# A change to a kernel

A Trainium2 kernel in raw Bass. Each change is traced through the code before it is run; then its result is given, and at the end why.

## The inputs

From the reference program:

~~~python
D_MODEL = 1024
BATCH = 1
SEQ = 256
DEPTH = 2
RET_HEADS = 4
RET_DK = 64
RET_DV = 128
RET_CHUNK = 128
RET_THETA = 10000.0
DSA_HEADS = 8
DSA_KV_HEADS = 2
DSA_DH = 64
DSA_ROT = DSA_DH // 4
ROPE_THETA = 500000.0
IDX_HEADS = 4
IDX_DH = 64
IDX_ROT = IDX_DH // 4
TOPK_MAX = 256
Q_BLOCK = 128
GLA_HEADS = 4
GLA_DK = 64
GLA_DV = 128
GLA_RANK = 16
GLA_TAU = 16.0
GLA_CHUNK = 64
N_BRANCH = 3
RMS_EPS = 1e-6
RET_W = RET_HEADS * RET_DV
DSA_W = DSA_HEADS * DSA_DH
GLA_W = GLA_HEADS * GLA_DV
IN_WIDTH = sum(w for _, w in IN_SPLITS)
CTX_LEN = 256
GRID_W = 64
ROPE_BASE = 10000.0
NORM_EPS = 1e-6
NEG_INF = -1e30
A_HEADS = 8
A_KV_HEADS = 2
A_HEAD_DIM = 64
A_WIDTH = A_HEADS * A_HEAD_DIM
A_KV_WIDTH = A_KV_HEADS * A_HEAD_DIM
WINDOW = 128
A_BLOCK = 128
B_GROUPS = 8
B_WIDTH = D_MODEL // 2
B_GROUP_DIM = B_WIDTH // B_GROUPS
CHUNK = 128
EVEN_MIX = A_WIDTH + B_WIDTH
EVEN_IN = A_WIDTH + 2 * A_KV_WIDTH + 2 * B_WIDTH + EVEN_MIX
C_HEADS = 16
C_NOPE = 64
C_ROPE = 32
C_V = 64
def setup_inputs(seed=0):
    out = dict(first_inputs(seed))
    for name, value in second_inputs(seed + 1).items():
        if name != "x":
            out[name + "_2"] = value
    return out
def setup_inputs(seed=0):
    import zlib
    import numpy as np
    out = dict(_drawn_inputs(seed))
    spreads = {}
    factors = {'pre_norm': 5.281,
     'post_norm': 8.0,
     'gla_w_lr': 8.0,
     'gla_b_lr': 8.0,
     'w_br_dsa': 3.219,
     'ctx_2': 3.865,
     'norm_g_2': 4.465,
     'b_ada_2': 4.242,
     'sink0_2': 8.0,
     'gm_ln_g_2': 8.0,
     'gm_ln_b_2': 8.0,
     'gm_bs_2': 8.0,
     'q_norm_2': 8.0,
     'w_qb_2': 2.836,
     'kv_norm_2': 8.0}
    for name, (base, spread) in spreads.items():
        noise = np.random.default_rng([zlib.crc32(name.encode()), seed]).standard_normal(out[name].shape)
        drawn = base * np.exp(spread * noise) if base else spread * noise
        out[name] = __import__('jax').numpy.asarray(drawn.astype(out[name].dtype))
    for name, factor in factors.items():
        out[name] = (out[name] * factor).astype(out[name].dtype)
    return out
~~~

## The kernel

This version passes the check below. Parts that the changes do not touch are left out, as marked.

~~~python
from contextlib import ExitStack
import numpy as np
import concourse.bass as bass
from concourse import mybir
from concourse.alu_op_type import AluOpType as ALU
F32 = mybir.dt.float32
F32R = mybir.dt.float32r
I32 = mybir.dt.int32
U8 = mybir.dt.uint8
ACT = mybir.ActivationFunctionType
AX = mybir.AxisListType.X
P = 128
D = 1024
KD = D // P
S = 256
TT = S // P
CT = 256 // P
# ... lines 18 to 22 left out
RING = 3
SLOT = 4096
# ... lines 25 to 52 left out
NT = TT + CT
# ... lines 54 to 62 left out
E_WIDE = ("e_g0", "e_g1", "e_o0", "e_o1")
# ... lines 64 to 76 left out
MLA_HEADS, MLA_QK, MLA_NOPE, MLA_V = 16, 96, 64, 64
# ... lines 78 to 97 left out
class Units:
    def __init__(self, units, before=None):
        self.start = dict(before.end) if before else {b: 0 for b in range(8)}
        self.at, self.per = {}, {b: 0 for b in range(8)}
        for name, bank in units:
# ... lines 103 to 106 left out
    def count(self, name):
        bank, n = self.at[name]
# ... lines 109 to 157 left out
def units_of_layer_e():
    n = [0, 0]
    def turn():
        n[0] += 1
        return 2 + (n[0] - 1) % 6
# ... lines 163 to 198 left out
def units_of_layer_o():
    n = [4, 0]
    def turn():
        n[0] += 1
        return 2 + (n[0] - 1) % 6
# ... lines 204 to 206 left out
    u = [(f"xT{t}{h}", turn()) for t in range(2) for h in range(2)]
    for name in O_STEPS:
        u += [(f"{name}{h}", turn()) for h in range(2)] if name[0] == "x" else [(name, proj())]
    u += [("adah4", proj()), ("o_g00", proj()), ("o_g01", proj())]
    u += [("kvT", turn()), ("kpT", turn())]
    u += [(f"on{h}", turn()) for h in range(MLA_HEADS)]
    u += [(f"ov{t}{h}", turn()) for t in range(NT) for h in range(2)]
    u += [("qaT", turn())]
    u += [(f"oqb{t}{c}", turn()) for t in range(TT) for c in range(3)]
    u += [(f"o_g1{t}", proj()) for t in range(TT)]
    u += [(f"oqT{j}", turn()) for j in range(8)] + [("adah5", proj())]
    for p in range(MLA_HEADS + 3):
        if 2 <= p < MLA_HEADS + 2:
            u += [(f"mp{2 * p - 4}", 6), (f"mp{2 * p - 3}", 7)]
        if p < MLA_HEADS:
            b = (4, 0)[p % 2]
            u += [(f"ml{2 * p}", b), (f"ml{2 * p + 1}", b + 1)]
        if p == 0:
# ... lines 225 to 231 stand in the diff
    with ctx:
        def sem(name):
            return ctx.enter_context(nc.semaphore(name))
        def pool_of(stack):
            return lambda name, shape, dt=F32: stack.enter_context(nc.sbuf_tensor(name, shape, dt))
        def first_of(name, shape, dt=F32):
            with ExitStack() as own:
                return own.enter_context(nc.sbuf_tensor(name, shape, dt))
        sb = pool_of(ctx)
        bank = [ctx.enter_context(nc.psum_tensor(f"bank{b}", [P, 512], F32)) for b in range(8)]
        ring_low = first_of("ring_low", [P, RING, SLOT], F32R)
        ring = sb("ring", [P, RING, SLOT])
        X = first_of("X", [P, TT + CT, D])
        sb("x_rows", [P, TT, D])
        xhi1 = sb("xhi1", [P, KD, S], F32R)
# ... lines 247 to 260 left out
        y_high = first_of("y_high", [P, KD, S], F32R)
# ... lines 262 to 266 left out
        hT = sb1("hT", [P, KD, S])
        L = sb1("L", [P, 2, 512])
        PT = sb1("PT", [P, 2, 512])
        xlo1 = sb1("xlo1", [P, KD, S], F32R)
        merge_high = first_of("merge_high", [P, KD, 512], F32R)
# ... lines 272 to 290 left out
        turn = sb1("turn", [P, TT, 40])
# ... lines 292 to 296 left out
        out_high = first_of("out_high", [P, 2, KD, 512], F32R)
        qiT = sb1("qiT", [P, 2, S])
        kiT = sb1("kiT", [P, S])
        qdT = sb1("qdT", [P, 4, S])
        kdT = sb1("kdT", [P, 2, S])
        qrT = sb1("qrT", [P, 2, S])
        krT = sb1("krT", [P, 2, S])
        gqT = sb1("gqT", [P, 2, S])
        gkT = sb1("gkT", [P, 2, S])
        bcum = sb1("bcum", [P, 2, S])
        KL = sb1("KL", [P, 2, 2, S])
# ... lines 308 to 313 left out
        aT = sb1("aT", [RANK, S])
# ... lines 315 to 331 left out
        reset = kc[:, K_RESET:K_RESET + 256]
        freq = col[:, C_FREQ:C_FREQ + 40]
        posi = col[:, C_POS:C_POS + TT].bitcast(I32)
        sel = col[:, C_SEL:C_SEL + PICK]
        one.close()
        two = ExitStack()
        sb2 = pool_of(two)
# ... lines 339 to 344 stand in the diff
        PT2 = LP[:, 4:8, :]
        PT3 = LP[:, 4:12, :].rearrange("p (h b) (t c) -> p h (b t) c", h=4, t=4).rearrange("p h (b t) c -> p h b t c", b=NT)
        xhi = sb2("xhi", [P, KD, NT * P], F32R)
        wide = sb2("wide", [P, KD, 512], F32R)
        gbr = sb2("gbr", [P, 2, D])
        hsc2 = sb2("hsc2", [P, 2, KD])
        hsh2 = sb2("hsh2", [P, 2, KD])
        st2 = sb2("st2", [P, 64])
# ... lines 353 to 360 left out
        wide_late = first_of("wide_late", [P, KD, 512], F32R)
# ... lines 362 to 369 left out
        ert = sbe("ert", [P, 4, 320])
        lay_e.close()
        sbo = pool_of(lay_o)
        okT = sbo("okT", [MLA_QK, MLA_HEADS, NT * P])
        oqT = sbo("oqT", [MLA_QK, MLA_HEADS, S])
        ova = sbo("ova", [P, NT, D])
# ... lines 376 to 381 stand in the diff
        L2e, PT2e = hT2[:, 0:4, :], hT2[:, 4:8, :]
        e_tmp = [eu[:, 2 + i, :] for i in range(2)]
        msum3 = [L2[:, m, :] for m in range(2)]
        e_rot = kk[:, K_EROT:K_EROT + 128].rearrange("p (q t c) -> p q t c", q=2, t=TT)
        o_rot = kk[:, K_OROT:K_OROT + 64].rearrange("p (q t c) -> p q t c", q=2, t=TT)
        near = kk[:, K_NEAR:K_NEAR + 1024].rearrange("p (t c) -> p t c", t=TT)
# ... lines 388 to 391 left out
        otmp = Y2[:].rearrange("p t d -> p (t d)")[:, TT * 1536:TT * 1536 + 512]
# ... lines 393 to 395 left out
        kvT, kpe = X[:, TT, 0:NT * P], X[0:MLA_QK, TT, NT * P:2 * NT * P]
        oqa = X[:, TT + 1, 0:TT * 256].rearrange("p (t c) -> p t c", t=TT)
        qaT = X[:, TT + 1, 512:512 + 2 * S].rearrange("p (k s) -> p k s", k=2)
# ... lines 399 to 404 left out
        def event(name):
            if name not in E_:
                E_[name] = sem(name)
            return E_[name]
# ... lines 409 to 417 left out
        PLAIN = [(l, m) for l in range(DEPTH) for m in range(MERGES) if not summed_on_pe(l, m)]
        SUMS1 = len(PLAIN)
        def sum_number(l, m):
            return PLAIN.index((l, m)) + 1
        def chunk2(name):
            return [n for n, _, _ in CH2].index(name)
        SLOT2 = {name: (BASE2 + at) % RING for name, _, at in CH2}
# ... lines 425 to 427 left out
        def arrived1(eng, name, l):
            p = SLOT1[name]
            at = [n for n, _ in CH1].index(name)
            eng.wait_ge(slot_full[p], 16 * (BEFORE1[p] + l * PER1[p] + sum(SLOT1[n] == p for n, _ in CH1[:at + 1])))
        def previous1(name):
            at = [n for n, _ in CH1].index(name)
            return [n for n, _ in CH1[:at] if SLOT1[n] == SLOT1[name]][-1:]
        def landed_count(name):
            return BEFORE2[SLOT2[name]] + sum(SLOT2[n] == SLOT2[name] for n, _, _ in CH2[:chunk2(name) + 1])
        def arrived2(eng, name):
            eng.wait_ge(slot_full[SLOT2[name]], 16 * landed_count(name))
        def previous(name):
            return [n for n, _, _ in CH2[:chunk2(name)] if SLOT2[n] == SLOT2[name]][-1:]
# ... lines 441 to 445 left out
        def out_piece(h, i):
            slot = SLOT1[f"out{h}"]
            c = slice(i * 1024, (i + 1) * 1024)
            return (ring[:, slot, c], out_high[:, h, 2 * i:2 * i + 2, :].rearrange("p k c -> p (k c)"), ring_low[:, slot, c])
        SPLIT1 = {name: q + 1 for q, (name, _, _) in enumerate(PIECES1)}
        ENDS1 = sorted(SPLIT1.values())
        INNER1 = len(PIECES1) - len(ENDS1)
        def piece1(q):
            name, i, _ = PIECES1[q]
            return name, i, ring[:, SLOT1[name], i * PIECE:(i + 1) * PIECE]
        def merge_piece(m, i):
            slot = SLOT1[f"merge{m}"]
            c = slice(i * 1024, (i + 1) * 1024)
            return ring[:, slot, c], merge_high[:, 2 * i:2 * i + 2, :].rearrange("p k c -> p (k c)"), ring_low[:, slot, c]
# ... lines 460 to 470 left out
        def piece(q):
            name, i = E_SPLIT[q // SPLIT_PIECES], q % SPLIT_PIECES
            c = slice(i * 1024, (i + 1) * 1024)
            return name, i, ring[:, SLOT2[name], c], ring_low[:, SLOT2[name], c]
        def wide_piece(j, i):
            c = slice(i * 1024, (i + 1) * 1024)
# ... lines 477 to 482 stand in the diff
            else:
                eng.wait_ge(event("piece_used"), q - q // SPLIT_PIECES + 1)
        def last1(c):
            name = c
            if name == "idx":
                return "idx1"
# ... lines 489 to 497 left out
        def filled(eng, u, name):
            b, n = u.count(name)
            eng.wait_ge(bank_full[b], n + 1)
            return bank[b]
        def emptied(eng, u, name):
            b, n = u.count(name)
            eng.wait_ge(bank_free[b], n + 2)
# ... lines 505 to 510 left out
        def _(sp):
            def load(n, slot, width):
                sp.dma_start(ring[:, slot, 0:width], weights[n][:, 0:width]).then_inc(slot_full[slot], 16)
            sp.dma_start(col[:], cols).then_inc(event("col_in"), 16)
            for c in range(RING):
                load(c, c, CH0[c][1])
                if c == 1:
                    sp.dma_start(X[:, 0:TT, :], x.rearrange("(t p) d -> p t d", p=P)).then_inc(event("x_in"), 16)
# ... lines 519 to 521 left out
            for l in range(DEPTH):
                for c, (name, width) in enumerate(CH1):
# ... lines 524 to 527 left out
                    for old in previous1(name):
                        if old in SPLIT1:
                            sp.wait_ge(event("lo1_ready"), l * len(PIECES1) + SPLIT1[old])
                        elif old.startswith("ada") and not summed_on_pe(l, int(old[3])):
                            sp.wait_ge(event("ada_sum"), sum_number(l, int(old[3])))
                        else:
                            filled(sp, lay1[l], last1(old))
                    slot = SLOT1[name]
                    sp.dma_start(ring[:, slot, 0:width],
                                 weights[l * len(CH1) + (len(CH0) + c)][:, 0:width]).then_inc(slot_full[slot], 16)
# ... lines 538 to 543 left out
            sp.dma_start(X[:, TT:NT, :], context.rearrange("(t p) d -> p t d", p=P)).then_inc(event("ctx_in"), 16)
            for c, (name, width, _) in enumerate(CH2):
                if c < RING:
                    filled(sp, lay1[-1], ("out00", "out10", "out11")[c])
                for old in previous(name):
                    if old.startswith("adah"):
                        sp.wait_ge(event("ada_sum"), SUMS1 + int(old[4]) - 3)
# ... lines 551 to 558 left out
            for t in range(TT):
                sp.wait_ge(event("out_ready"), t + 1)
                sp.dma_start(out[0, t * P:(t + 1) * P, :], Y2[:, t, :]).then_inc(stored, 16)
# ... lines 562 to 565 left out
        def _(pe):
            def begin(u, name):
                b, n = u.count(name)
                pe.wait_ge(bank_free[b], n + 1)
                return bank[b]
            def done(u, name, ins):
                ins.then_inc(bank_full[u.at[name][0]], 1)
# ... lines 573 to 587 left out
            def ada_summed(u, name, rows, count):
                pe.wait_ge(event("ada_sum"), count)
# ... lines 590 to 610 left out
            def project_split(name, l, part=None):
                for q, (n, i, width) in enumerate(PIECES1):
# ... lines 613 to 619 left out
                    for t in range(TT):
                        o = bank[lay1[l].at[f"{name}{t}"][0]]
                        for j in range(rows):
                            k = i * rows + j
                            hi, low = xhi1[:, k, t * P:(t + 1) * P], xlo1[:, k, t * P:(t + 1) * P]
# ... lines 625 to 656 left out
            for l in range(DEPTH):
# ... lines 658 to 661 left out
                slot = landed("idx")
# ... lines 663 to 680 left out
                slot = landed("gla_qk")
# ... lines 682 to 815 left out
                def merge_half(m, t):
                    for i in (2 * t, 2 * t + 1):
                        pe.wait_ge(event("merge_low"), merge_count(l, m, i))
                        for r in range(TT):
                            o = begin(u, f"merge{m}{r}") if i == 0 else bank[u.at[f"merge{m}{r}"][0]]
                            for k in (2 * i, 2 * i + 1):
                                hi, low = xhi1[:, k, r * P:(r + 1) * P], xlo1[:, k, r * P:(r + 1) * P]
                                whole, rest = merge_high[:, k, :], ring_low[:, SLOT1[f"merge{m}"], k * 512:(k + 1) * 512]
# ... lines 824 to 854 left out
                for name in ("ret_g", "dsa_g", "gla_g") + tuple(f"merge{m}" for m in range(MERGES)):
                    split = name[0:5] == "merge" and int(name[5]) >= SPLIT_FROM[l]
                    slot = None if name in SPLIT1 or split else landed(name)
# ... lines 858 to 872 left out
                for b, name in enumerate(("retT", "dsaT", "glaT")):
                    slot = landed(f"br{b}")
# ... lines 875 to 894 left out
                slots = [landed("out0"), landed("out1")]
                for t in range(TT):
                    for h in range(2):
                        emptied(pe, u, f"yT{t}{h}")
                    for h in range(2):
                        ps = begin(u, f"out{t}{h}")
                        for k in range(KD):
# ... lines 902 to 909 left out
                            hi, low = y_high[:, k, t * P:(t + 1) * P], xlo1[:, k, t * P:(t + 1) * P]
                            whole, rest = out_high[:, h, k, :], ring_low[:, slots[h], k * 512:(k + 1) * 512]
# ... lines 912 to 914 left out
            def landed2(name):
                arrived2(pe, name)
                return SLOT2[name]
            def project_wide(u, name, j, t):
                ps = begin(u, name)
                for k in range(KD):
                    if k % 2 == 0:
                        pe.wait_ge(event("wide_low"), 4 * j + k // 2 + 1)
                    hi, low = xhi[:, k, t * P:(t + 1) * P], xlo[:, k, t * P:(t + 1) * P]
                    whole = wide_late if j == len(E_WIDE) - 1 else wide
                    rest = ring_low[:, SLOT2[E_WIDE[j]], k * 512:(k + 1) * 512]
# ... lines 926 to 928 left out
            def project2(u, name, slot, t, width):
                ps = begin(u, name)
                for k in range(KD):
                    mm = pe.matmul(ps[:, 0:width], hT2[:, k, t * P:(t + 1) * P],
                                   ring[:, slot, k * width:(k + 1) * width], start=(k == 0), stop=(k == KD - 1))
                done(u, name, mm)
# ... lines 935 to 944 left out
            slot = landed2("e_kv")
# ... lines 946 to 950 left out
            for q in range(len(E_SPLIT) * SPLIT_PIECES):
# ... lines 952 to 957 left out
                for n, t in enumerate(E_ORDER):
# ... lines 959 to 963 left out
                    for k in range(2 * i, 2 * i + 2):
                        at = slice((k % 2) * 512, (k % 2) * 512 + 512)
                        hi, lo_ = xhi[:, k, t * P:(t + 1) * P], xlo[:, k, t * P:(t + 1) * P]
                        whole, rest = whi[:, q % 2, at], piece(q)[3][:, at]
# ... lines 968 to 1029 left out
            for g in range(E_STEPS):
# ... lines 1031 to 1056 left out
                if g == 4:
                    slot = landed2("e_ws")
# ... lines 1059 to 1085 left out
            def gates_turned(n):
                slot = landed2(f"o_g{n}")
# ... lines 1088 to 1103 left out
            slot = landed2("o_kvb")
# ... lines 1105 to 1108 left out
            for t in range(NT):
                for h in range(2):
                    ps = begin(u, f"ov{t}{h}")
                    done(u, f"ov{t}{h}", pe.matmul(ps[:, :], kvT[:, t * P:(t + 1) * P],
                                                   ring[:, slot, D + h * 512:D + h * 512 + 512], start=True, stop=True))
# ... lines 1114 to 1117 left out
            slot = landed2("o_qb")
            for t in range(TT):
                for c in range(3):
                    ps = begin(u, f"oqb{t}{c}")
                    for k in range(2):
                        mm = pe.matmul(ps[:, :], qaT[:, k, t * P:(t + 1) * P],
                                       ring[:, slot, k * 1536 + c * 512:k * 1536 + c * 512 + 512],
# ... lines 1125 to 1132 left out
            ada_summed(u, "adah5", msum3[1], SUMS1 + 2)
            for j in range(8):
                emptied(pe, u, f"oqT{j}")
            for h in range(MLA_HEADS):
# ... lines 1137 to 1145 left out
            def o_values(j):
                for i in range(4 * j, 4 * j + 4):
                    emptied(pe, u, f"mp{i}")
                ps = begin(u, f"mo{j}")
                for b in range(NT):
                    for r in range(2):
                        h = 2 * j + r
# ... lines 1153 to 1159 stand in the diff
                if p < MLA_HEADS:
                    for i in (2 * p, 2 * p + 1):
                        t, h = O_UNITS[i]
                        ps = begin(u, f"ml{i}")
                        done(u, f"ml{i}", pe.matmul(ps[:, :], oqT[:, h, t * P:(t + 1) * P], okT[:, h, :], start=True, stop=True))
                if p == 0:
# ... lines 1166 to 1177 stand in the diff
            def step(ins):
                steps[0] += 1
                ins.then_inc(event("act_step"), 1)
            def settle():
                act.wait_ge(event("act_step"), steps[0])
            act.dma_start(ident[:], ident_in).then_inc(event("x_in"), 16)
# ... lines 1184 to 1187 left out
            def copy_out(u, name, dst, func=ACT.Copy, scale=1.0):
# ... lines 1189 to 1191 left out
            def ada_out(u, name, rows, last=None):
                if last:
                    filled(act, u, last)
                copy_out(u, "s_" + name, rows)
            def norm_x1(l, t):
                act.wait_ge(event("x_ready"), l * TT + (t + 1))
                act.activation(Y[:, t, :], X[:, t, :], ACT.Square, accum_out=st[:, t:t + 1]).then_inc(event("x_ssq"), 1)
# ... lines 1199 to 1209 left out
            def norm_x2(n, order, parts, part, signal, counts):
                c = slice(*parts[part])
                for i in range(*parts[part]):
# ... lines 1213 to 1215 left out
                    act.activation(Y2[:, t, :], X[:, t, :], ACT.Square, accum_out=st2[:, i:i + 1]).then_inc(event("h2_ssq"), 1)
                act.wait_ge(event("h2_var"), 2 * n + part + 1)
                act.activation(st2[:, 8:12][:, c], st2[:, 4:8][:, c], ACT.Sqrt).then_inc(event("h2_std"), 1)
# ... lines 1219 to 1229 left out
            for l in range(DEPTH):
# ... lines 1231 to 1246 left out
                def high(first, last):
                    for q in range(first, last):
# ... lines 1249 to 1253 left out
                        act.activation(whi1[:, q % BUFFERS, :], w, ACT.Copy).then_inc(event("hi1_ready"), 1)
                for t in range(TT):
# ... lines 1256 to 1258 left out
                    act.activation(xhi1[:, :, c], hT[:, :, c], ACT.Copy).then_inc(event("xhi1_ready"), 1)
# ... lines 1260 to 1316 left out
                def head_sums(kind, o, at):
                    for t in range(TT):
                        ps = filled(act, u, f"{o}{t}")
                        for h in range(4):
                            settle()
                            ins = act.activation(junk[:], ps[:, h * P:(h + 1) * P], ACT.Square,
                                                 accum_out=st[:, at + 4 * t + h:at + 4 * t + h + 1])
# ... lines 1324 to 1329 left out
                def merge_halves_high(g):
# ... lines 1331 to 1341 left out
                    for i in (2 * t, 2 * t + 1):
                        w, whole, _ = merge_piece(m, i)
                        act.activation(whole, w, ACT.Copy).then_inc(event("merge_high"), 1)
# ... lines 1345 to 1393 left out
                for h in range(2):
                    arrived1(act, f"out{h}", l)
                    for i in range(4):
                        w, whole, _ = out_piece(h, i)
                        act.activation(whole, w, ACT.Copy).then_inc(event("out_high"), 1)
                for t in range(TT):
                    for h in range(2):
                        ps = filled(act, u, f"yT{t}{h}")
                        act.activation(y_high[:, 4 * h:4 * h + 4, t * P:(t + 1) * P], ps[:, :].rearrange("p (k c) -> p k c", k=4),
                                       ACT.Copy).then_inc(event("y_high_ready"), 1)
                    for h in range(2) if t == 0 else ():
                        copy_out(u, f"gb{h}", gpb[:, h * 512:(h + 1) * 512])
                for t in range(TT):
                    for h in range(2):
# ... lines 1408 to 1411 left out
                        act.activation(L[:, 0, :], ps[:, :], ACT.Square, accum_out=st[:, 72 + 2 * t + h:73 + 2 * t + h]).then_inc(event("o_ssq"), 1)
# ... lines 1413 to 1427 left out
            def rows_high(t):
                emptied(act, u, f"xT{t}0")
                emptied(act, u, f"xT{t}1")
                act.activation(xhi[:, :, t * P:(t + 1) * P], hT2[:, :, t * P:(t + 1) * P], ACT.Copy).then_inc(event("xhi_ready"), 1)
# ... lines 1432 to 1436 left out
            def split_high(q):
                name, i, w, _ = piece(q)
# ... lines 1439 to 1442 left out
                act.activation(whi[:, q % 2, :], w, ACT.Copy).then_inc(event("hi_ready"), 1)
            def wide_high(j, i):
# ... lines 1445 to 1451 left out
                w, whole, _ = wide_piece(j, i)
                act.activation(whole, w, ACT.Copy).then_inc(event("wide_high"), 1)
            def mixed_high(t):
                for h in range(2):
                    ps = filled(act, u, f"eyT{t}{h}")
                    act.activation(xhi[:, 4 * h:4 * h + 4, t * P:(t + 1) * P], ps[:, :].rearrange("p (k c) -> p k c", k=4),
                                   ACT.Copy).then_inc(event("yhi_ready"), 1)
# ... lines 1459 to 1493 left out
            for t in range(NT):
                act.wait_ge(event("ln_c"), t + 1)
                act.activation(PT2e[:, t, :], evv[:, t, :], ACT.Square, accum_out=st2[:, 16 + t:17 + t]).then_inc(event("ln_ssq"), 1)
            act.wait_ge(event("ln_var"), 1)
            act.activation(st2[:, 24:28], st2[:, 20:24], ACT.Sqrt).then_inc(event("ln_std"), 1)
            for g in range(E_STEPS):
# ... lines 1500 to 1512 left out
                if g < 12:
                    for i in (2 * g, 2 * g + 1):
                        t, heads = E_UNITS[i]
                        act.wait_ge(event("e_max"), i + 1)
                        if t < TT:
                            h = heads[0]
                            act.activation(L2e[:, i % 4, :], L2e[:, i % 4, :], ACT.Exp, bias=mx2[:, t, h:h + 1],
                                           accum_out=sm2[:, t, h:h + 1]).then_inc(event("e_exp"), 1)
# ... lines 1521 to 1552 left out
            for t in range(NT):
                emptied(act, u, f"o_kv{t}")
                act.activation(PT2[:, t, 0:P], okv[:, t, 0:P], ACT.Square, accum_out=st2[:, 32 + t:33 + t]).then_inc(event("o_ssq2"), 1)
            for t in range(TT):
                emptied(act, u, f"o_q{t}")
                act.activation(PT2[:, t, 256:512], oqa[:, t, :], ACT.Square, accum_out=st2[:, 36 + t:37 + t]).then_inc(event("o_ssq2"), 1)
            act.wait_ge(event("o_var2"), 1)
            act.activation(st2[:, 48:54], st2[:, 40:46], ACT.Sqrt).then_inc(event("o_std2"), 1)
# ... lines 1561 to 1563 left out
            copy_rows(u, "kvT", kvT, ps[:, :], ACT.Copy, scale=col[:, C_KVN:C_KVN + 1])
            ps = filled(act, u, "kpT")
            copy_rows(u, "kpT", kpe[64:96, :], ps[64:96, :])
            for h in range(0, MLA_HEADS, 2):
# ... lines 1568 to 1572 left out
            step(act.activation(qaT[:, 0, :], ps[:, 0:S], ACT.Copy, scale=col[:, C_QN:C_QN + 1]))
            copy_rows(u, "qaT", qaT[:, 1, :], ps[:, S:2 * S], ACT.Copy, scale=col[:, C_QN + 1:C_QN + 2])
            for t in range(TT):
                for c in (0, 2):
                    copy_out(u, f"oqb{t}{c}", q2[:, t, c * 512:(c + 1) * 512])
            for t in range(TT):
                emptied(act, u, f"o_g0{t}")
            act.activation(og[:, 0:4, :], og[:, 0:4, :], ACT.Silu).then_inc(event("osilu"), 1)
            for j in range(2):
                copy_out(u, f"o_g1{j}", og[:, 4 + 2 * j:6 + 2 * j, :], func=ACT.Silu)
            for j in range(0, 8, 2):
# ... lines 1584 to 1591 stand in the diff
                if p < MLA_HEADS:
                    for i in (2 * p, 2 * p + 1):
                        t, h = O_UNITS[i]
                        act.wait_ge(event("o_max"), i + 1)
                        ps = filled(act, u, f"ml{i}")
                        copy_rows(u, f"ml{i}", L2[:, i % 4, :], ps[:, :], ACT.Exp, bias=mx2[:, t, h:h + 1],
                                  accum_out=sm2[:, t, h:h + 1])
# ... lines 1599 to 1604 stand in the diff
                act.wait_ge(event("f_var"), t + 1)
                act.activation(st2[:, 8 + t:9 + t], st2[:, 4 + t:5 + t], ACT.Sqrt).then_inc(event("f_std"), 1)
        @block.gpsimd
        def _(pool):
            steps = [0]
            def step(ins):
                steps[0] += 1
                ins.then_inc(event("pool_step"), 1)
            def settle():
                pool.wait_ge(event("pool_step"), steps[0])
            whole = ti[:, 0, :].rearrange("p (t c) -> p t c", t=TT)
# ... lines 1616 to 1621 left out
            for dst, quarter in ((sinT, 0.0), (cosT, 0.25)):
                step(pool.tensor_scalar(turn[:], ang[:], 1.0 / (2 * np.pi), quarter, ALU.mult, ALU.add))
                settle()
                step(pool.tensor_scalar(turn[:], turn[:], ROUND, None, ALU.add))
                settle()
                step(pool.tensor_scalar(turn[:], turn[:], -ROUND, None, ALU.add))
                settle()
                for n, part in enumerate(TWO_PI):
                    if n > 0:
                        settle()
                    step(pool.tensor_scalar(whole, turn[:], part, None, ALU.mult))
                    settle()
                    step(pool.tensor_tensor(dst[:], ang[:] if n == 0 else dst[:], whole, ALU.subtract))
# ... lines 1635 to 1641 left out
            for l in range(DEPTH):
                u = lay1[l]
                def rotate(v, half, f0, heads):
# ... lines 1645 to 1648 left out
                    for q, (a, b) in enumerate(((x1, c), (x2, s), (x2, c), (x1, s))):
                        step(pool.tensor_tensor(T[q], a, b, ALU.mult))
                    settle()
                    step(pool.tensor_tensor(x1, T[0], T[1], ALU.subtract))
# ... lines 1653 to 1713 left out
            pool.tensor_copy(okT[64:96], kpe[64:96, :].unsqueeze(1).broadcast_to([32, MLA_HEADS, NT * P])).then_inc(event("okT_ready"), 1)
# ... lines 1715 to 1727 left out
        def _(dve):
# ... lines 1729 to 1747 left out
            def mod_sum(slot, rows, v):
                for k in range(KD):
# ... lines 1750 to 1752 left out
                    else:
                        settle()
                        ins = dve.scalar_tensor_tensor(rows, w, cst[:, k, v:v + 1], rows, ALU.mult, ALU.add)
                        if k == KD - 1:
                            ins.then_inc(event("ada_sum"), 1)
# ... lines 1758 to 1764 left out
            for b in (2, 3, 0, 1, 4, 5, 6, 7):
                dve.memset(bank[b][:, :], 0.0).then_inc(bank_free[b], 1)
# ... lines 1767 to 1769 left out
            def norm_x1(l, t):
# ... lines 1771 to 1775 left out
                dve.tensor_scalar(Y[:, t, :], X[:, t, :], st[:, 6 + t:7 + t], None, ALU.mult).then_inc(event("xn_ready"), 1)
# ... lines 1777 to 1798 left out
            def norm_x2(n, order, parts, part):
                first, last = parts[part]
                dve.wait_ge(event("h2_ssq"), NT * n + last)
# ... lines 1802 to 1806 left out
                for i in range(first, last):
                    t = order[i]
                    dve.tensor_scalar(Y2[:, t, :], X[:, t, :], st2[:, 28 + i:29 + i], None, ALU.mult).then_inc(event("h2_ready"), 1)
# ... lines 1810 to 1819 left out
            for l in range(DEPTH):
# ... lines 1821 to 1832 left out
                def low(first, last):
                    for q in range(first, last):
                        dve.wait_ge(event("hi1_ready"), l * len(PIECES1) + (q + 1))
                        dve.tensor_tensor(wlo1[:, q % BUFFERS, :], piece1(q)[2], whi1[:, q % BUFFERS, :],
                                          ALU.subtract).then_inc(event("lo1_ready"), 1)
                for t in range(TT):
                    dve.wait_ge(event("xhi1_ready"), l * TT + (t + 1))
                    c = slice(t * P, (t + 1) * P)
                    dve.tensor_tensor(xlo1[:, :, c], hT[:, :, c], xhi1[:, :, c], ALU.subtract).then_inc(event("xlo1_ready"), 1)
# ... lines 1842 to 1860 left out
                def scores(t, pieces):
                    n = P * (t + 1)
                    first = 0 if t == 0 else P
# ... lines 1864 to 1889 left out
                dve.tensor_scalar(Z[:, 1, :], ps[:, S:2 * S], lay[:, 17:18], None, ALU.add).then_inc(free(u, "z"), 1)
# ... lines 1891 to 1947 left out
                def gla_take(i):
                    kind = LEVELS[i]
                    for r in range(2):
                        ps = filled(dve, u, f"g{i}_{r}")
                        if kind == "cross":
                            dve.tensor_copy(AT[:, r, 2], ps[:, 0:2 * P].rearrange("p (j c) -> p j c", j=2)).then_inc(free(u, f"g{i}_{r}"), 1)
# ... lines 1954 to 1962 left out
                        ins.then_inc(free(u, f"g{i}_{r}"), 1)
# ... lines 1964 to 1993 left out
                for name in ("ret_g", "dsa_g", "gla_g") + tuple(f"merge{m}" for m in range(MERGES)):
                    for t in range(TT):
                        if name in SPLIT1:
                            low(40 + 4 * g, min(44 + 4 * g, len(PIECES1)))
                        if next_half(l, g):
                            m, half = next_half(l, g)
                            for i in (2 * half, 2 * half + 1):
                                w, whole, rest = merge_piece(m, i)
                                dve.wait_ge(event("merge_high"), merge_count(l, m, i))
                                dve.tensor_tensor(rest, w, whole, ALU.subtract).then_inc(event("merge_low"), 1)
# ... lines 2004 to 2011 left out
                        for i in (g - 5, g - 4) if g in (5, 7, 9) else ():
                            tq, heads = DSA_UNITS[i]
                            n, nh = P * (tq + 1), len(heads)
                            first = 0 if tq == 0 else P
# ... lines 2016 to 2048 left out
                def out_rest(h):
                    for i in range(4):
                        w, whole, rest = out_piece(h, i)
                        dve.wait_ge(event("out_high"), 8 * l + 4 * h + i + 1)
                        dve.tensor_tensor(rest, w, whole, ALU.subtract).then_inc(event("out_low"), 1)
# ... lines 2054 to 2084 left out
                for t in range(TT):
                    for h in range(2):
# ... lines 2087 to 2089 left out
                        dve.tensor_tensor(xlo1[:, 4 * h:4 * h + 4, c], ps[:, :].rearrange("p (k c) -> p k c", k=4),
                                          y_high[:, 4 * h:4 * h + 4, c], ALU.subtract).then_inc(free(u, f"yT{t}{h}"), 1)
                out_rest(1)
                for t in range(TT):
# ... lines 2094 to 2108 left out
                    dve.scalar_tensor_tensor(X[:, t, :], Y[:, t, :], st[:, 8 + t:9 + t], X[:, t, :], ALU.mult, ALU.add).then_inc(event("x_ready"), 1)
# ... lines 2110 to 2138 left out
            def rows_low(i):
                dve.wait_ge(event("xhi_ready"), i + 1)
                c = slice(E_ORDER[i] * P, (E_ORDER[i] + 1) * P)
                dve.tensor_tensor(xlo[:, :, c], hT2[:, :, c], xhi[:, :, c], ALU.subtract).then_inc(event("xlo_ready"), 1)
            def split_low(q):
                _, _, w, rest = piece(q)
                dve.wait_ge(event("hi_ready"), q + 1)
                dve.tensor_tensor(rest, w, whi[:, q % 2, :], ALU.subtract).then_inc(event("lo_ready"), 1)
            def wide_low(j, i):
                dve.wait_ge(event("wide_high"), 4 * j + i + 1)
                w, whole, rest = wide_piece(j, i)
                dve.tensor_tensor(rest, w, whole, ALU.subtract).then_inc(event("wide_low"), 1)
# ... lines 2151 to 2166 left out
            for t in range(NT):
# ... lines 2168 to 2170 left out
                dve.tensor_scalar(evv[:, t, :], evv[:, t, :], st2[:, 12 + t:13 + t], None, ALU.subtract).then_inc(event("ln_c"), 1)
            dve.wait_ge(event("ln_ssq"), NT)
            dve.tensor_scalar(st2[:, 20:24], st2[:, 16:20], 1.0 / 512, EPS, ALU.mult, ALU.add).then_inc(event("ln_var"), 1)
# ... lines 2174 to 2208 left out
            def mixed_low(t):
                for h in range(2):
# ... lines 2211 to 2213 left out
                    dve.tensor_tensor(xlo[:, 4 * h:4 * h + 4, c], ps[:, :].rearrange("p (k c) -> p k c", k=4),
                                      xhi[:, 4 * h:4 * h + 4, c], ALU.subtract).then_inc(free(u, f"eyT{t}{h}"), 1)
# ... lines 2216 to 2300 left out
            dve.tensor_scalar(st2[:, 44:46], st2[:, 36:38], 1.0 / 256, EPS, ALU.mult, ALU.add).then_inc(event("o_var2"), 1)
            dve.wait_ge(event("o_std2"), 1)
            step(dve.reciprocal(st2[:, 58:64], st2[:, 48:54]))
            settle()
            for t in range(NT):
                ins = dve.tensor_scalar(okv[:, t, 0:P], okv[:, t, 0:P], st2[:, 58 + t:59 + t], None, ALU.mult)
# ... lines 2307 to 2309 left out
            for t in range(TT):
                ins = dve.tensor_scalar(oqa[:, t, :], oqa[:, t, :], st2[:, 62 + t:63 + t], None, ALU.mult)
# ... lines 2312 to 2315 left out
            for h in range(1, MLA_HEADS, 2):
# ... lines 2317 to 2324 left out
            mod_sum2("adah5", msum3[1], 1)
# ... lines 2326 to 2329 left out
            mod_out(u, "adah5", 5, 3, (1, 1))
            emptied(dve, u, "adah4")
            emptied(dve, u, "adah5")
            diagonal(DG3, 0)
            def o_gated(j):
# ... lines 2335 to 2337 left out
                ps = filled(dve, u, f"mo{j}")
                dve.tensor_tensor(hT2[:, j, 0:S], ps[:, 0:S], og[:, j, :], ALU.mult).then_inc(free(u, f"mo{j}"), 1)
            def o_normal(h):
                for i in (2 * h, 2 * h + 1):
                    emptied(dve, u, f"ml{i}")
                step(dve.reciprocal(r2[:, 0:TT, h], sm2[:, 0:TT, h]))
                settle()
# ... lines 2345 to 2358 stand in the diff
                add_half(u, "oout", t, 1, 0, Y2[:, t, 512:1024]).then_inc(event("x3_ready"), 1)
                if t == 0:
                    dve.wait_ge(event("fing_in"), 16)
                dve.wait_ge(event("f_ssq"), t + 1)
                dve.tensor_scalar(st2[:, 4 + t:5 + t], st2[:, t:t + 1], 1.0 / D, EPS, ALU.mult, ALU.add).then_inc(event("f_var"), 1)
                dve.wait_ge(event("f_std"), t + 1)
                step(dve.reciprocal(st2[:, 28 + t:29 + t], st2[:, 8 + t:9 + t]))
                settle()
                dve.scalar_tensor_tensor(Y2[:, t, :], X[:, t, :], st2[:, 28 + t:29 + t], fing, ALU.mult,
# ... lines 2368 to 2414 left out
    for name, width, _ in CH2:
# ... lines 2416 to 2433 left out
        at = C_LAY + l * LAYC
# ... lines 2435 to 2462 left out
    for at, half in ((K_EROT, 16), (K_OROT, 8)):
# ... lines 2464 to 2490 left out
~~~

## The check

Each version is built for the chip and then run in the instruction-level simulator with its race detector on. The run must end, and the outputs must be finite and agree with the reference within bounds. A version can fail by a data race, a semaphore race, a deadlock, NaN or inf, wrong values, a read of memory that it has not written, or a refusal by the build. The simulator fills memory that was never written with NaN and refuses most reads of bytes that still belong to an earlier tile. The race detector takes semaphore waits and drains, with what follows from them, as order. Queue order serves between TensorE's matmuls and transposes, except in the row-tile case below; on another engine it does not order a compute instruction's write after an earlier compute instruction's read, whatever the distance. It also counts as data races, when nothing orders them, two engines on one PSUM bank and 32-partition quadrant, reads included; two matmuls from different row tiles of one tiling mode into one bank and quadrant; and two Pool instructions in which different Q7 cores both read or both write the same 16 partitions, the cores being counted from each operand's start partition. A wait on an engine's compute instruction covers its earlier compute instructions. Most reads of SBUF or PSUM bytes last written under another tensor's name are refused, padding included.

## Change 1, to the kernel above

~~~diff
--- before.py
+++ after.py
@@ -225,7 +225,7 @@
             u += [(f"gb0{h}", proj()) for h in range(2)]
         if p >= 4 and p % 2 == 0:
             u.append((f"mo{p // 2 - 2}", 2 + (p // 2) % 2))
-    u += [(f"oout{t}{h}", turn()) for t in range(TT) for h in range(2)]
+    u += [("oout00", 4), ("oout01", 5), ("oout10", 0), ("oout11", 1)]
     return u
 def build(nc, x, weights, cols, k1, gmask, ident_in, wlr, context, k2, out):
     ctx = ExitStack()
@@ -339,6 +339,7 @@
         Y2 = first_of("Y2", [P, NT, D])
         whi = sb2("whi", [P, 2, 1024], F32R)
         evv = sb2("evv", [P, NT, 512])
+        hT2_low = first_of("hT2_low", [P, KD, NT * P], F32R)
         hT2 = sb2("hT2", [P, KD, NT * P])
         LP = first_of("LP", [P, 12, 512])
         L2 = LP[:, 0:4, :]
@@ -376,6 +377,8 @@
         og = sbo("og", [P, KD, S])
         lay_o.close()
         two.close()
+        xhif = xhi[:].rearrange("p k s -> p (k s)")
+        y_hi, y_lo = xhif[:, 0:KD * S].rearrange("p (k s) -> p k s", k=KD), hT2_low[:, :, S:2 * S]
         q2 = Y2[:].rearrange("p t d -> p (t d)")[:, 0:TT * 1536].rearrange("p (t c) -> p t c", t=TT)
         DG2 = [Y2[:, v, :].rearrange("p (k c) -> p k c", k=KD) for v in range(2)]
         DG3 = Y2[:, NT - 1, :].rearrange("p (k c) -> p k c", k=KD)
@@ -477,6 +480,15 @@
             buf = wide_late if j == len(E_WIDE) - 1 else wide
             slot = SLOT2[E_WIDE[j]]
             return (ring[:, slot, c], buf[:, 2 * i:2 * i + 2, :].rearrange("p k c -> p (k c)"), ring_low[:, slot, c])
+        def last_piece(q):
+            h, i = q // 4, q % 4
+            slot = SLOT2[f"o_o{h}"]
+            c = slice(i * 1024, (i + 1) * 1024)
+            if h == 0:
+                whole = wide[:, 2 * i:2 * i + 2, :].rearrange("p k c -> p (k c)")
+            else:
+                whole = whi[:, i, :] if i < 2 else xhif[:, i * 1024:(i + 1) * 1024]
+            return ring[:, slot, c], whole, ring_low[:, slot, c]
         def piece_used(eng, q):
             if q % SPLIT_PIECES == SPLIT_PIECES - 1:
                 filled(eng, le, f"{E_SPLIT[q // SPLIT_PIECES]}{E_ORDER[-1]}")
@@ -1153,7 +1165,23 @@
                         mm = pe.matmul(ps[64 * r:64 * r + 64, 0:S].rearrange("p (t c) -> p t c", t=TT),
                                        ova[:, b, h * 64:(h + 1) * 64], PT3[:, h % 4, b], start=(b == 0), stop=(b == NT - 1))
                 done(u, f"mo{j}", mm)
+            def project_last(t, h, first, last):
+                ps = begin(u, f"oout{t}{h}") if first == 0 else bank[u.at[f"oout{t}{h}"][0]]
+                for k in range(first, last):
+                    pe.wait_ge(event("oy_low"), k + 1)
+                    if k % 2 == 0:
+                        pe.wait_ge(event("last_low"), 4 * h + k // 2 + 1)
+                    at = slice((k % 2) * 512, (k % 2) * 512 + 512)
+                    _, whole, rest = last_piece(4 * h + k // 2)
+                    hi, low = y_hi[:, k, t * P:(t + 1) * P], y_lo[:, k, t * P:(t + 1) * P]
+                    for n, (a, b) in enumerate(((hi, whole), (hi, rest), (low, whole))):
+                        mm = pe.matmul(ps[:, :], a, b[:, at], start=(k == 0 and n == 0), stop=(k == KD - 1 and n == 2))
+                if last == KD:
+                    done(u, f"oout{t}{h}", mm)
             for p in range(MLA_HEADS + 3):
+                if p >= MLA_HEADS:
+                    t, h = divmod(p - MLA_HEADS, 2)
+                    project_last(t, h, 0, 4)
                 if 2 <= p < MLA_HEADS + 2:
                     o_turn(2 * p - 4)
                     o_turn(2 * p - 3)
@@ -1166,12 +1194,9 @@
                     gate_rows(u, 0, DG3, DEPTH + 3)
                 if p >= 4 and p % 2 == 0:
                     o_values(p // 2 - 2)
-            for j in range(MLA_HEADS // 2):
-                emptied(pe, u, f"mo{j}")
-            slots = [landed2("o_o0"), landed2("o_o1")]
             for t in range(TT):
                 for h in range(2):
-                    project2(u, f"oout{t}{h}", slots[h], t, 512)
+                    project_last(t, h, 4 if 2 * t + h < 3 else 0, KD)
         @block.scalar
         def _(act):
             steps = [0]
@@ -1584,8 +1609,16 @@
                 ps = filled(act, u, f"oqT{j}")
                 copy_rows(u, f"oqT{j}", oqT[:, 2 * j:2 * j + 2, :], ps[0:MLA_QK, :].rearrange("p (a b) -> p a b", a=2),
                           ACT.Copy, scale=MLA_SCALE)
-            for p in range(MLA_HEADS + 2):
-                if p >= 2:
+            def last_high(q):
+                if q % 4 == 0:
+                    arrived2(act, f"o_o{q // 4}")
+                w, whole, _ = last_piece(q)
+                act.activation(whole, w, ACT.Copy).then_inc(event("last_high"), 1)
+            def values_high(j):
+                emptied(act, u, f"mo{j}")
+                act.activation(y_hi[:, j, :], hT2[:, j, 0:S], ACT.Copy).then_inc(event("oy_high"), 1)
+            for p in range(MLA_HEADS + 5):
+                if 2 <= p < MLA_HEADS + 2:
                     for i in (2 * p - 4, 2 * p - 3):
                         t, h = O_UNITS[i]
                         copy_out(u, f"mp{i}", PT3[:, h % 4, :, t])
@@ -1599,6 +1632,10 @@
                 if p == 0:
                     for h in range(2):
                         copy_out(u, f"gb0{h}", gbr[:, 0, h * 512:(h + 1) * 512])
+                if p % 2 and p < MLA_HEADS:
+                    last_high(p // 2)
+                if p >= 6 and p % 2 == 0:
+                    values_high((p - 6) // 2)
             for t in range(TT):
                 act.wait_ge(event("x3_ready"), t + 1)
                 act.activation(Y2[:, TT + t, :], X[:, t, :], ACT.Square, accum_out=st2[:, t:t + 1]).then_inc(event("f_ssq"), 1)
@@ -2345,14 +2382,26 @@
                 for i in (2 * h, 2 * h + 1):
                     t = O_UNITS[i][0]
                     dve.tensor_scalar(L2[:, i % 4, :], L2[:, i % 4, :], r2[:, t, h:h + 1], None, ALU.mult).then_inc(event("o_norm"), 1)
-            for p in range(MLA_HEADS + 4):
+            def last_low(q):
+                w, whole, rest = last_piece(q)
+                dve.wait_ge(event("last_high"), q + 1)
+                dve.tensor_tensor(rest, w, whole, ALU.subtract).then_inc(event("last_low"), 1)
+            def values_low(j):
+                dve.wait_ge(event("oy_high"), j + 1)
+                dve.tensor_tensor(y_lo[:, j, :], hT2[:, j, 0:S], y_hi[:, j, :], ALU.subtract).then_inc(event("oy_low"), 1)
+            for p in range(MLA_HEADS + 6):
                 if p < MLA_HEADS:
                     for i in (2 * p, 2 * p + 1):
                         t, h = O_UNITS[i]
                         ps = filled(dve, u, f"ml{i}")
                         dve.tensor_reduce(mx2[:, t, h:h + 1], ps[:, :], AX, ALU.max, negate=True).then_inc(event("o_max"), 1)
+                if 2 <= p <= MLA_HEADS and p % 2 == 0:
+                    last_low(p // 2 - 1)
+                if p < MLA_HEADS:
                     o_normal(p)
-                if p >= 5 and p % 2:
+                if p >= 7 and p % 2:
+                    values_low((p - 7) // 2)
+                if 5 <= p < MLA_HEADS + 5 and p % 2:
                     o_gated((p - 5) // 2)
             for t in range(TT):
                 step(add_half(u, "oout", t, 0, 0, Y2[:, t, 0:512]))
~~~

### Trace

1. The hunks in order.
- Units: `oout00`, `oout01`, `oout10`, `oout11` move to banks 4, 5, 0, 1.
- Allocation: `hT2_low` is a first_of [P, 8, 512] F32R over the bytes of `hT2`.
- Views: `xhif` is `xhi` flattened to 4096 columns. `y_hi` is columns 0:2048 as [P, 8, 256]. `y_lo` is `hT2_low[:, :, 256:512]`.
- `last_piece(q)`: q 0..3 use `wide` as the high part. q 4 and 5 use `whi[:, 0]` and `whi[:, 1]`. q 6 and 7 use `xhif` columns 2048:3072 and 3072:4096. The rest goes to `ring_low`.
- PE: `project_last` makes three products per k, its first halves at p = 16, 17, 18. The `emptied` waits on mo, the `landed2` calls and `project2` are removed.
- ACT: `last_high`, `values_high`, loop to p = 20, events `last_high` and `oy_high`.
- DVE: `last_low`, `values_low`, loop to p = 21, events `last_low` and `oy_low`.

2. Banks. Is bank 4 free for `oout00` at p = 16? The ml units use `b = (4, 0)[p % 2]`: p = 14 takes 4 and 5, p = 15 takes 0 and 1. `begin` waits on `bank_free`, and the list places the oout units after all ml units. mp stays on 6 and 7, mo on 2 and 3. Group `oout00` stays open from p = 16 to the end, with no other group in bank 4, so its has_written bits survive. `start` is set only at k = 0, n = 0, and the second call takes k from 4. For (1,1), 2t+h = 3 gives first = 0, so `begin` is run there once. The accumulation is whole.

3. Counts. `last_high(q)` at ACT p = 1, 3, ..., 15 gives q = 0..7. `last_low(q)` at DVE p = 2, 4, ..., 16 gives q = 0..7 and waits for q + 1. `values_high(j)` at p = 6, 8, ..., 20 gives j = 0..7. `values_low(j)` at p = 7, 9, ..., 21 gives j = 0..7. PE waits for `last_low` at 4h + k//2 + 1, with maximum 8, and `oy_low` at k + 1, also maximum 8. Each event has one incrementing engine.

4. Can the engines wait in a circle? PE at p = 16 needs `oy_low` 4, which is DVE p = 13. That needs `oy_high` 4 from ACT p = 12, which needs mo3 emptied by `o_gated(3)` at DVE p = 11, and mo3 was issued by PE at p = 10. At DVE p = 13 the ml26 and ml27 banks come from PE p = 13. The last case: `oy_low` 8 is DVE p = 21, ACT p = 20, `o_gated(7)` at DVE p = 19, mo7 at PE p = 18, issued before the final halves. The first case: DVE p = 2 waits for ACT p = 1, which waits for the `o_o0` load. The SP lines for that load are partly left out, but the removed PE waits release no slot. The chain is acyclic.

5. Names and aliases of the values. `o_gated` writes `hT2[:, j, 0:S]` and both ACT and DVE read it under `hT2`. `y_lo` is written and read under `hT2_low`, in columns 256:512, which `o_gated` never touches. Their old contents are the context rows, used by projections whose results DVE has long since processed. `y_hi` is written by ACT, ordered to DVE by `oy_high`, and to PE through `oy_low`. `xhif` 2048:4096 does not meet `y_hi`. DVE reads `ring` and writes `ring_low` over the same elements, and PE reads `ring_low` after `last_low`. F32R operands on both sides of the matmuls match. These close.

6. Removed waits. PE used `emptied(mo j)` to be sure of hT2. Now `oy_low` at k + 1 follows `oy_high`, which follows `emptied(act, u, f"mo{j}")`, so the values are ordered. The arrival of the weights is carried by `arrived2` on ACT, then `last_high`, then `last_low`.

7. What lies under `whi`? `Y2 = first_of("Y2", [P, NT, D])` allocates 4096 floats per partition and frees them at once. The next lines are `whi = sb2(... [P, 2, 1024])` and `evv = sb2(... [P, NT, 512])`, 2048 floats each. So `whi[:, 0]` occupies the bytes of `Y2[:, 0, :]`, `whi[:, 1]` those of `Y2[:, 1, :]`, and `evv` those of `Y2[:, 2:4]`. In layer o, `q2` is Y2 flat 0:3072, hence under `whi` too. ACT first writes `whi[:, 0]` at p = 9, after ml units whose `oqT` came from q2, so the early side is ordered by data flow. DG3 at `Y2[:, 3]` is clear of it.

8. The late side of `whi`: who writes Y2 while PE still reads it? Final PE order is (0,0) k 4..7, (0,1) k 4..7, (1,0) k 4..7, then (1,1) k 0..7. In (1,1), k = 0 and 1 take `last_piece(4)`, so the moving operand is `whi[:, 0, 0:512]` and `whi[:, 0, 512:1024]`. k = 2 and 3 take `whi[:, 1]`. The DVE tail starts with `add_half(u, "oout", t, 0, 0, Y2[:, t, 0:512])`. The body of `add_half` is left out, but a printed line suffices: `dve.scalar_tensor_tensor(Y2[:, t, :], X[:, t, :], ...)` writes all of `Y2[:, 0, :]` at t = 0.

9. What orders that write after PE's (1,1) reads? At t = 0, DVE has waited for the oout00 and oout01 results, and for `f_ssq` and `f_std`, which ACT raises from `x3_ready` of the same t. `fing_in` is a load. None of the printed waits includes `oout10` or `oout11`. PE raises `bank_full` of bank 5 after (0,1), with twelve matmuls of (1,0) and then the reads of `whi` still ahead. So the DVE write and the PE read of `whi[:, 0]` are unordered. If the Y2 argument of `add_half` is its scratch output, which its use in the passing version suggests, the write is earlier still: right after `oout00`, with about thirty PE matmuls between.

10. Could the same overlap harm `wide` or `xhi`? No printed tail line writes them. For t = 1 the DVE writes `Y2[:, 1, :]` with its last store after `oout11`. If `add_half` uses `Y2[:, 1, 0:512]` as scratch after `oout10`, it also meets PE's k = 2 reads of `whi[:, 1]`. ACT's Square goes to `Y2[:, TT + t, :]`, over evv, clear of `whi`.

11. Weighing. The before version read plain `ring` and `hT2` in this tail, so Y2 was free scratch. Now the high halves of `o_o1` live in its first two rows until the last projection. On every schedule the pair in step 9 has no order. In timing, the DVE write probably lands before the PE read, so the same spot could also show as a read of bytes last written under Y2, or as wrong values in output rows 128 to 255. The detector's report of the unordered pair is the expected first failure, with the foreign-name refusal as the runner-up.

Verdict before the run: it fails with a data race (chance of passing: 5 in 100).

### Result

The version failed with a data race.

~~~text
RaceCondition: Single-core race (core 0)
WRITE(LP) without proper synchronization with prior op READ(wide) which is DVE instruction #1067, but this WRITE is only synchronized with DVE instructions through #1066.
Prior Instruction I-9394 : DVE TensorTensor wait:S[last_high]>=2 out=[dt.float32r@ring_low_set+1024:[[12288, 128], [1, 1024]]] in=[dt.float32@ring_set+1024:[[12288, 128], [1, 1024]], dt.float32r@wide_set+1024:[[4096, 128], [1, 1024]]] op=AluOpType.subtract  update:S[last_low]++1
Current Instruction I-6853 : ACT Activation wait:S[bank_full6]>=51 out=[dt.float32@LP_set+5120:[[6144, 128], [256, 4], [1, 128]]] in=[dt.float32@bank6_set:[[512, 128], [1, 512]], 0, 1, 0] func=ActivationFunctionType.Copy  update:S[bank_free6]++1
~~~

## Trying a fix

ACT's write to `LP` at 5120 has no order after DVE's read of `wide` at 1024. `LP` is a `first_of` of 6144 floats, freed at once; `xhi` and `wide` follow, 4096 each. So LP 5120 is `wide` 1024: `PT3` for h % 4 = 3, over the high part of q = 1. The write is the mp6 copy in ACT's p = 5, the read `last_low(1)` in DVE's p = 4; bank 6 is ACT's. The `last_piece` line choosing `wide` set it off. The same slip puts q = 0 under PT3 2, q = 6 and 7 under PT3 0 and 1, `y_hi` under `L2`; steps 8 and 9 found `whi`. Needed are bytes dead while read. `xhi1` lies over X rows 2 and 3, whose `kvT`, `kpe`, `oqa`, `qaT` are spent; the ring slot outside both o_o slots likely holds only spent weights; the upper half of `wide` is clear; xhif 2048:4096 frees once mo6 is emptied.

~~~diff
--- before.py
+++ after.py
@@ -379,5 +379,5 @@
         two.close()
         xhif = xhi[:].rearrange("p k s -> p (k s)")
-        y_hi, y_lo = xhif[:, 0:KD * S].rearrange("p (k s) -> p k s", k=KD), hT2_low[:, :, S:2 * S]
+        y_hi, y_lo = xhi1[:, :, :], hT2_low[:, :, S:2 * S]
         q2 = Y2[:].rearrange("p t d -> p (t d)")[:, 0:TT * 1536].rearrange("p (t c) -> p t c", t=TT)
         DG2 = [Y2[:, v, :].rearrange("p (k c) -> p k c", k=KD) for v in range(2)]
@@ -484,9 +484,12 @@
             h, i = q // 4, q % 4
             slot = SLOT2[f"o_o{h}"]
+            spare = RING * (RING - 1) // 2 - SLOT2["o_o0"] - SLOT2["o_o1"]
             c = slice(i * 1024, (i + 1) * 1024)
-            if h == 0:
+            if i < 2:
+                whole = ring_low[:, spare, (2 * h + i) * 1024:(2 * h + i + 1) * 1024]
+            elif h == 0:
                 whole = wide[:, 2 * i:2 * i + 2, :].rearrange("p k c -> p (k c)")
             else:
-                whole = whi[:, i, :] if i < 2 else xhif[:, i * 1024:(i + 1) * 1024]
+                whole = xhif[:, i * 1024:(i + 1) * 1024]
             return ring[:, slot, c], whole, ring_low[:, slot, c]
         def piece_used(eng, q):
@@ -1633,8 +1636,11 @@
                     for h in range(2):
                         copy_out(u, f"gb0{h}", gbr[:, 0, h * 512:(h + 1) * 512])
-                if p % 2 and p < MLA_HEADS:
+                if p % 2 and p < 12:
                     last_high(p // 2)
                 if p >= 6 and p % 2 == 0:
                     values_high((p - 6) // 2)
+                if p == MLA_HEADS + 2:
+                    last_high(6)
+                    last_high(7)
             for t in range(TT):
                 act.wait_ge(event("x3_ready"), t + 1)
@@ -2396,6 +2402,9 @@
                         ps = filled(dve, u, f"ml{i}")
                         dve.tensor_reduce(mx2[:, t, h:h + 1], ps[:, :], AX, ALU.max, negate=True).then_inc(event("o_max"), 1)
-                if 2 <= p <= MLA_HEADS and p % 2 == 0:
+                if 2 <= p <= 12 and p % 2 == 0:
                     last_low(p // 2 - 1)
+                if p == MLA_HEADS + 2:
+                    last_low(6)
+                    last_low(7)
                 if p < MLA_HEADS:
                     o_normal(p)
~~~

No high part then lies under live LP or Y2 bytes, and no allocation grows. Pieces 6 and 7 are made at p = 18, after `emptied` of mo6, whose DVE release comes at p = 17; PE needs them only after its loop, so counts stay 8 and no circle forms. The risk is in unprinted lines: the spare ring slot or the context half of `hT2` may serve something late, perhaps `fing`. Bounds on values also stay untested. Chance of passing: 73 in 100.

The patched version passed the check.

The run confirms that the new places pass the check; the patched version was not run on a chip. It shows no late use of the spare ring slot that the check objects to. That slot's spent contents and `hT2`'s context half were guesses at left-out lines. The patch cures the fault and keeps all three products. It gives up the early preparation of pieces 6 and 7, which ACT now copies at p = 18 instead of p = 13 and 15. No hunk was tested alone.

## Why change 1 failed

The deciding rule, as the message applies it, is that a write must be ordered after another engine's earlier read of the same bytes, whatever names the two use. Before the change, the printed code of this loop used neither `xhi` nor `wide`: the last projection read `ring` and `hT2`, so the `mp` copies could fill `PT3` freely.

Harm goes beyond the pair: PE needs the overwritten piece from p = 16. By the code a chip would compute wrong values too; not run.

The trace in hindsight. The outcome was reached by a wrong cause: steps 7 to 9 decided it with `whi` against `Y2`, while the message names `wide` against `LP`.

Step 5, "These close", is false, since `y_hi` shares bytes with live `L2`. Step 9, "about thirty PE matmuls between", is loose: 12 + 12 = 24 come before the first read of `whi[:, 0]` in (1,1), and 29 before the last. Step 11, "the expected first failure", is false: the `LP` pair came first. Its "the high halves of `o_o1` live in its first two rows" is true only of pieces 4 and 5; pieces 6 and 7 lay in `xhif`. Step 10 looked only at tail writers of `wide`, so it missed the loop's `mp` copies.

The `Y2` fault stands in the failing version's printed code, though no run reported it. The patched version lacks it, because `last_piece` no longer uses `whi`. The earlier write that step 9 supposes rests on the left-out body of `add_half`.

To carry over. When a change gives a new use to a buffer laid over a released one, map both in floats and check every access under the other name to the same bytes, in the main loop as well as in the tail: each must be ordered before the new data's first write or after its last read.
